# A change to a kernel

A Trainium2 kernel in raw Bass. Each change is traced through the code before it is run; then its result is given, and at the end why.

## The inputs

From the reference program:

~~~python
D_MODEL = 1024
BATCH = 1
SEQ = 256
DEPTH = 1
DEC_BATCH = 8
DEC_SEQ = 8
PAST_LEN = 2048
PAGE_SIZE = 128
N_META = 16
HA_HEADS = 4
HA_DK = 128
HA_DV = 128
HA_QK = HA_HEADS * HA_DK
HA_WIDTH = HA_HEADS * HA_DV
HA_IN = 2 * HA_QK + 2 * HA_WIDTH
HA_CHUNK = 64
HB_HEADS = 8
HB_HEAD = 64
HB_WIDTH = HB_HEADS * HB_HEAD
LORA_W = 64
LORA_A = 64
LORA_G = 128
RWKV_IN = 3 * HB_WIDTH + LORA_W + LORA_A + LORA_G
D_IN = HA_IN + RWKV_IN
MIX_WIDTH = HA_WIDTH + HB_WIDTH
PEER_HEADS = 8
N_KEYS = 128
N_EXPERTS = N_KEYS * N_KEYS
D_KEY = 256
PEER_TOPK = 16
PEER_BLOCK = 256
EPS = 1e-6
GN_EPS = 64e-5
kernel_name = 'hymba_hgrn2_rwkv7_peer_step'
_drawn_inputs = setup_inputs
def setup_inputs(seed: int = 0) -> dict:
    key = jax.random.key(seed)
    ks = iter(jax.random.split(key, 40))
    nrm = lambda shape, scale: scale * jax.random.normal(next(ks), shape, jnp.float32)
    return {
        'x_prompt': nrm((BATCH, SEQ, D_MODEL), 1.0),
        'x_sample': nrm((DEC_BATCH, DEC_SEQ, D_MODEL), 1.0),
        'state_hgrn': nrm((DEPTH, DEC_BATCH, HA_HEADS, HA_DK, HA_DV), 0.5),
        'state_rwkv': nrm((DEPTH, DEC_BATCH, HB_HEADS, HB_HEAD, HB_HEAD), 0.3),
        'state_shift': nrm((DEPTH, DEC_BATCH, RWKV_IN), 1.0),
        'meta_tokens': nrm((N_META, D_MODEL), 1.0),
        'norm1': 1.0 + nrm((DEPTH, D_MODEL), 0.02),
        'w_in': nrm((DEPTH, D_MODEL, D_IN), D_MODEL ** -0.5),
        'lb_theta': nrm((DEPTH + 1, HA_QK), 0.3),
        'hgrn_norm': 1.0 + nrm((DEPTH, HA_WIDTH), 0.02),
        'mu_shift': jax.random.uniform(next(ks), (DEPTH, RWKV_IN), jnp.float32),
        'w0': jax.random.uniform(next(ks), (DEPTH, HB_WIDTH), jnp.float32, -5.0, 0.5),
        'w_w2': nrm((DEPTH, LORA_W, HB_WIDTH), 0.05),
        'a0': nrm((DEPTH, HB_WIDTH), 0.1),
        'a_w2': nrm((DEPTH, LORA_A, HB_WIDTH), 0.05),
        'g_w2': nrm((DEPTH, LORA_G, HB_WIDTH), LORA_G ** -0.5),
        'k_k': 0.85 + nrm((DEPTH, HB_WIDTH), 0.05),
        'k_a': 1.0 + nrm((DEPTH, HB_WIDTH), 0.05),
        'r_k': nrm((DEPTH, HB_WIDTH), 0.1),
        'ln_w': 1.0 + nrm((DEPTH, HB_WIDTH), 0.02),
        'ln_b': nrm((DEPTH, HB_WIDTH), 0.01),
        'w_out': nrm((DEPTH, MIX_WIDTH, D_MODEL), 0.5 * MIX_WIDTH ** -0.5),
        'norm2': 1.0 + nrm((DEPTH, D_MODEL), 0.02),
        'peer_wq': nrm((DEPTH, D_MODEL, PEER_HEADS * D_KEY), D_MODEL ** -0.5),
        'peer_keys': nrm((DEPTH, 2, N_KEYS, D_KEY // 2), (D_KEY // 2) ** -0.5),
        'peer_u': nrm((DEPTH, N_EXPERTS, D_MODEL), D_MODEL ** -0.5),
        'peer_v': nrm((DEPTH, N_EXPERTS, D_MODEL), 0.5),
        'norm_f': 1.0 + nrm((D_MODEL,), 0.02),
    }
def setup_inputs(seed=0):
    import zlib
    import numpy as np
    out = dict(_drawn_inputs(seed))
    spreads = {}
    factors = {'hgrn_norm': 3.094, 'ln_w': 3.539, 'ln_b': 15.288, 'norm_f': 9.692}
    for name, (base, spread) in spreads.items():
        noise = np.random.default_rng([zlib.crc32(name.encode()), seed]).standard_normal(out[name].shape)
        drawn = base * np.exp(spread * noise) if base else spread * noise
        out[name] = jnp.asarray(drawn.astype(out[name].dtype))
    for name, factor in factors.items():
        out[name] = (out[name] * factor).astype(out[name].dtype)
    return out
~~~

## The kernel

This version passes the check below. Parts that the changes do not touch are left out, as marked.

~~~python
from contextlib import ExitStack
import numpy as np
import concourse.bass as bass
from concourse import mybir
ALU = mybir.AluOpType
ACT = mybir.ActivationFunctionType
AX = mybir.AxisListType.X
F32 = mybir.dt.float32
F32R = mybir.dt.float32r
U32 = mybir.dt.uint32
P = 128
D = 1024
KD = D // P
META, SEQ, NS, LS = 16, 256, 8, 8
PROMPT = META + SEQ
SAMP0 = 288
C = SAMP0 + NS * LS
TW = [128, 128, C - 256]
HA, HB, HN = 4, 8, 64
FB = 14
# ... lines 21 to 25 left out
NMASK = 12
(M_ID, M_BU, M_BL, M_EU, M_SU, M_IU, M_TBU, M_TBL, M_TIU, M_HI, M_HO, M_B64) = range(NMASK)
def shape_constants():
# ... lines 29 to 45 left out
    col = np.arange(C)
# ... lines 47 to 60 left out
    misc = np.concatenate([restart, seq9, np.broadcast_to(np.arange(P, dtype=np.float32), (P, P)),
                           np.broadcast_to(pat.reshape(1, 288), (P, 288)), sum_h, sum_r, spread8.reshape(P, 4 * P)], axis=1)
    return m, np.ascontiguousarray(misc.astype(np.float32))
NMISC = C + 9 + P + 288 + 28 + 4 * P
def build_program(nc, inp, out):
    with ExitStack() as whole:
        names = [0]
        def sem(name):
            names[0] += 1
            return whole.enter_context(nc.semaphore(f"{name}_{names[0]}"))
        links = [0]
        dve_chain = sem("dve_chain")
        def linker(eng, s):
            def link(ins):
                links[0] += 1
                ins.then_inc(s, 1)
                eng.wait_ge(s, links[0])
            return link
        class Mem:
            def __init__(self):
                self.ctx = ExitStack()
            def sb(self, name, shape, dt=F32):
                names[0] += 1
                return self.ctx.enter_context(nc.sbuf_tensor(f"{name}_{names[0]}", shape, dt))
            def ps(self, name, shape):
                names[0] += 1
                return self.ctx.enter_context(nc.psum_tensor(f"{name}_{names[0]}", shape, F32))
            def free(self):
                self.ctx.close()
        base = Mem()
        ident = base.sb("identity", [P, P])
        iota = base.sb("iota", [P, P])
# ... lines 93 to 97 left out
        masks = mask_mem.sb("masks", [P, NMASK, P])
        misc = mask_mem.sb("misc", [P, NMISC])
        restart = misc[:, 0:C]
        seq9 = misc[:, C:C + 9]
        pat16 = misc[:, C + 9 + P:C + 9 + P + 144]
        pat8 = misc[:, C + 9 + P + 144:C + 9 + P + 288]
        own = C + 9 + P + 288
# ... lines 105 to 110 stand in the diff
        mix_mem = Mem()
        mixT = mix_mem.sb("mixT", [P, 8, C])
        zb_mem = Mem()
        zbT = zb_mem.sb("zbT", [P, FB, 289 + 9 * NS])
        za_mem = Mem()
        qT = za_mem.sb("qT", [P, HA, C])
        fT = za_mem.sb("fT", [P, HA, C])
        kT = za_mem.sb("kT", [P, HA, C])
# ... lines 119 to 157 stand in the diff
                        act.wait_ge(sq_done, i)
# ... lines 159 to 243 stand in the diff
                        act.activation(sig[:, n % 2, 0], pz[:, bank, 0:C], ACT.Sigmoid).then_inc(z_act, 1)
                    elif kind == "f":
                        act.activation(sig[:, n % 2, 0], pz[:, bank, 0:C], ACT.Sigmoid)
                        act.activation(sig[:, n % 2, 1], pz[:, bank, 0:C], ACT.Sigmoid, scale=-1.0).then_inc(z_act, 1)
                    else:
                        act.activation(zbT[:, i, 1:289], pz[:, bank, 0:288], ACT.Copy)
                        act.activation(zbT[:, i, 289:361].rearrange("p (s l) -> p s l", l=9)[:, :, 1:9],
                                       pz[:, bank, 288:C].rearrange("p (s l) -> p s l", l=8),
                                       ACT.Copy).then_inc(z_act, 1)
# ... lines 253 to 278 stand in the diff
                        dve.tensor_tensor(dst[:, i], pz[:, bank, 0:C], sig[:, n % 2, 0], ALU.mult).then_inc(z_dve, 1)
                    else:
                        dve.tensor_scalar(fT[:, i], sig[:, n % 2, 0], lbt[:, 1, i:i + 1], lbt[:, 0, i:i + 1],
                                          ALU.mult, ALU.add)
                        dve.tensor_scalar(kT[:, i], sig[:, n % 2, 1], lbt[:, 1, i:i + 1], None,
                                          ALU.mult).then_inc(z_dve, 1)
        t2.free()
# ... lines 286 to 311 left out
        with nc.Block() as block:
            @block.gpsimd
            def _(pool):
                pool.memset(prod16[:], 0.0).then_inc(prod_zero, 1)
                pool.memset(prod8[:], 0.0).then_inc(prod_zero, 1)
                pool.memset(suf16[:], 1.0).then_inc(prod_zero, 1)
                pool.memset(suf8[:], 1.0).then_inc(prod_zero, 1)
# ... lines 319 to 402 left out
            def _(act):
                for i in range(3):
                    act.wait_ge(kt_full, i + 1)
                    act.activation(ktok[0:TW[i], i], psK[0:TW[i]], ACT.Copy).then_inc(kt_free, 1)
# ... lines 407 to 409 left out
        s_mem = Mem()
        sts = s_mem.sb("sts", [P, NCH, HA, P])
        sth = s_mem.sb("sth", [P, NS, HA, P])
        stn = s_mem.sb("stn", [P, NS, HA, P])
        vexp = s_mem.sb("vexp", [P, 2, NS, P])
        osq = s_mem.sb("osq", [P, HA, C])
        rsh = s_mem.sb("rsh", [8, 2, 1, C])
# ... lines 417 to 425 stand in the diff
                sp.dma_start(sth[:], inp["state_h"]).then_inc(hs_in, 16)
                sp.wait_ge(st_ready, NCH)
                sp.dma_start(out["hgrn_p"], sts[:, NCH - 1]).then_inc(hst_out, 16)
                sp.wait_ge(st_ready, NCH + 2 * HA)
                sp.dma_start(out["hgrn_s"], stn[:]).then_inc(hst_out, 16)
                sp.wait_ge(hst_out, 32)
            @block.tensor
            def _(pe):
                for c in range(NCH):
                    if c >= 4:
                        pe.wait_ge(kv_free, c - 3)
# ... lines 437 to 475 left out
            def _(pool):
                for h in range(HA):
                    if h >= 2:
                        pool.wait_ge(kv_full, NCH + 2 * (h - 1))
                    pool.tensor_tensor(vexp[0:96, h % 2], vtok[0:96, 2, h:h + 1, :].to_broadcast([96, NS, P]),
                                       seq9[0:96, 0:NS].unsqueeze(2).to_broadcast([96, NS, P]), ALU.mult) \
                        .then_inc(vexp_ready, 1)
            @block.vector
            def _(dve):
                for c in range(NCH):
# ... lines 486 to 494 left out
                    ins.then_inc(st_ready, 1)
                    dve.wait_ge(st_ready, c + 1)
                    dve.sem_inc(kv_free, 1)
                dve.wait_ge(hs_in, 16)
                for h in range(HA):
                    for g in range(2):
                        n = NCH + 2 * h + g
                        dve.wait_ge(kv_full, n + 1)
                        for s in range(4):
                            ins = dve.scalar_tensor_tensor(out=stn[:, 4 * g + s, h], in0=sth[:, 4 * g + s, h],
                                                           scalar=f8[:, h, 4 * g + s:4 * g + s + 1],
                                                           in1=kv[:, n % 4, P * s:P * s + P], op0=ALU.mult, op1=ALU.add)
# ... lines 507 to 520 stand in the diff
            @block.scalar
            def _(act):
                for h in range(HA):
                    act.wait_ge(o_full, h + 1)
                    act.activation(osq[:, h], po[:, h, 0:C], ACT.Square).then_inc(sq_ready, 1)
                act.wait_ge(ms_full, 1)
                act.activation(rsh[0:8, 0, 0], kv[0:8, 0, 0:C], ACT.Sqrt, bias=epsc[0:8, 0:1], scale=1.0 / P) \
                    .then_inc(rt_h, 1)
# ... lines 529 to 569 left out
            def _(sp):
                sp.dma_start(lora[:], inp["lora"].rearrange("p (a f) -> p a f", a=2)).then_inc(lora_in, 16)
                sp.wait_ge(sh_done, 2)
                sp.dma_start(out["shift"], sh_out[:]).then_inc(shout, 16)
                sp.wait_ge(shout, 16)
            @block.gpsimd
            def _(pool):
                pool.memset(ARx[64:128, :, 0::2], 0.0).then_inc(zeroed, 1)
                pool.wait_ge(zeroed, 1)
                pool.memset(ARx[0:64, :, 1::2], 0.0).then_inc(zeroed, 1)
                pool.wait_ge(zeroed, 2)
                pool.memset(bk[:], 0.0).then_inc(zeroed, 1)
                pool.memset(vr[:], 0.0).then_inc(zeroed, 1)
                pool.tensor_copy(sh_out[:, :, 0:1], zbT[:, :, PROMPT:PROMPT + 1]).then_inc(sh_done, 1)
                pool.tensor_copy(sh_out[:, :, 1:1 + NS], samp(zbT)[:, :, :, 8]).then_inc(sh_done, 1)
# ... lines 585 to 669 left out
                    dve.scalar_tensor_tensor(out=zm[:, f, 0:SAMP0], in0=zm[:, f, 0:SAMP0], scalar=col("mu", f),
                                             in1=zbT[:, f, 1:289], op0=ALU.mult, op1=ALU.add)
                    dve.scalar_tensor_tensor(out=zs8(zm)[:, f], in0=zs8(zm)[:, f], scalar=col("mu", f),
                                             in1=samp(zbT)[:, f, :, 1:9], op0=ALU.mult, op1=ALU.add).then_inc(zm_done, 1)
# ... lines 674 to 757 left out
        for i, q, name, _, _, _, who in ops:
# ... lines 759 to 762 left out
        with nc.Block() as block:
            @block.tensor
            def _(pe):
                for i in range(3):
                    w, cs = TW[i], slice(P * i, P * i + TW[i])
                    first = order6.index((i, 0, "N2"))
                    for n in range(NSC):
# ... lines 770 to 775 left out
                        bank = pb6[:, n % 8]
                        if n < 8:
                            j, kind = divmod(n, 2)
# ... lines 779 to 805 left out
            def _(dve):
                dn = 0
                for i in range(3):
# ... lines 809 to 814 left out
                    for n in range(NSC):
                        dve.wait_ge(sc_full, NSC * i + n + 1)
                        bank = pb6[0:w, n % 8, :, 0:w]
                        j, kind = divmod(n, 2)
# ... lines 819 to 877 left out
        with nc.Block() as block:
            @block.sync
            def _(sp):
                sp.dma_start(ss[:], inp["state_r"]).then_inc(rs_in, 16)
                sp.wait_ge(st_done, 5)
                sp.dma_start(out["rwkv_p"], st[:, 0]).then_inc(rst_out, 16)
                sp.wait_ge(ns_free, 4)
                sp.dma_start(out["rwkv_s"], ss[:]).then_inc(rst_out, 16)
            @block.gpsimd
            def _(pool):
                pool.memset(xb[:], 0.0).then_inc(z7, 1)
                pool.memset(ub[:], 0.0).then_inc(z7, 1)
                for h in range(HB):
                    if h >= 2:
                        pool.wait_ge(spread_used, h - 1)
                    pool.tensor_tensor(uv[0:96, h % 2, 1], vr[0:96, 2, hv(h)].unsqueeze(1).to_broadcast([96, 9, HN]),
                                       seq9[0:96].unsqueeze(2).to_broadcast([96, 9, HN]), ALU.mult).then_inc(spread, 1)
# ... lines 895 to 1035 left out
            def _(act):
# ... lines 1037 to 1044 left out
                act.activation(ub[0:96], psU[0:96], ACT.Copy).then_inc(u_ready, 1)
                act.wait_ge(y_full, 5)
                act.activation(yT[:, :, 256:C], psY[:, 0:384].rearrange("p (j t) -> p j t", j=4), ACT.Copy).then_inc(y_taken, 1)
# ... lines 1048 to 1051 left out
        m9 = Mem()
        wo = m9.sb("wo", [P, 8, D])
        x1 = m9.sb("x1", [P, 3, D])
        xn9 = m9.sb("xn9", [P, 3, D])
        rs9 = m9.sb("rs9", [P, 16])
        r8 = m9.sb("r8", [8, 2, C])
        ps9 = Mem()
# ... lines 1059 to 1069 stand in the diff
            @block.sync
# ... lines 1071 to 1083 stand in the diff
                    return pe.matmul(pmix[0:TW[i], 2 * i + g], mixT[:, f, P * i:P * i + TW[i]],
                                     wo[:, f, 512 * g:512 * g + 512], start=f == 0, stop=f == 7)
                for j in range(4):
                    if j >= 2:
                        pe.wait_ge(c_ready, j - 1)
# ... lines 1089 to 1095 stand in the diff
                    if f == 0:
                        pe.wait_ge(c_ready, 4)
                        pe.wait_ge(ysq_ready, 4)
                        for j in range(4):
                            ins = pe.matmul(pstat[0:8, 0, 0:C], row_sum_r(j), ysq[:, j], start=j == 0, stop=j == 3)
                        ins.then_inc(var_full, 1)
                    if f == 1:
                        pe.wait_ge(inv_ready, 1)
                        for j in range(4):
                            if j >= 2:
                                pe.wait_ge(y_scaled, j - 1)
                            pe.matmul(pstat[:, j % 2, 0:C], spread8(j), r8[:, 1], start=True, stop=True).then_inc(spread_full, 1)
                def transposes(i):
                    w = TW[i]
                    pe.wait_ge(rn9, i + 1)
                    for n in range(KD * i, KD * i + KD):
                        if n == 0:
                            pe.wait_ge(y_scaled, 4)
                        if n % 4 == 0 and n >= 8:
                            pe.wait_ge(xl_done, n // 4 - 1)
                        ins = pe.transpose(ptr[:, n // 4 % 2, n % 4, 0:w], xn9[0:w, i, P * (n % KD):P * (n % KD) + P],
                                           ident[0:w, 0:w])
                        if n % 4 == 3:
                            ins.then_inc(tr9_full, 1)
                for i in range(3):
                    for f in range(4, 8):
# ... lines 1122 to 1128 stand in the diff
                    if i:
                        transposes(i - 1)
                transposes(2)
            @block.scalar
            def _(act):
                for j in range(4):
                    act.wait_ge(c_ready, j + 1)
                    act.activation(ysq[:, j], yc[:, j], ACT.Square).then_inc(ysq_ready, 1)
                act.wait_ge(var_full, 1)
                act.activation(r8[:, 0], pstat[0:8, 0, 0:C], ACT.Sqrt, bias=epsc[0:8, 1:2], scale=1.0 / HN).then_inc(sd_ready, 1)
                def root(i):
                    w = TW[i]
                    act.wait_ge(x1_ready, i + 1)
# ... lines 1142 to 1145 left out
                def high(i):
                    for n in range(KD * i, KD * i + KD):
                        if n % 4 == 0:
                            act.wait_ge(tr9_full, n // 4 + 1)
                        for a, b, c0 in KEEP[i]:
                            ins = act.activation(xh[:, n % KD, c0:c0 + b - a], ptr[:, n // 4 % 2, n % 4, a:b], ACT.Copy,
                                                 scale=col("norm2", n % KD))
                        if n % 4 == 3:
                            ins.then_inc(xh_done, 1)
# ... lines 1155 to 1158 left out
            def _(dve):
                link = linker(dve, dve_chain)
                for j in range(4):
                    dve.wait_ge(mu_full, j + 1)
                    dve.scalar_tensor_tensor(out=yc[:, j], in0=pstat[:, j % 2, 0:C], scalar=-1.0 / HN, in1=yT[:, j],
                                             op0=ALU.mult, op1=ALU.add).then_inc(c_ready, 1)
                dve.wait_ge(sd_ready, 1)
                dve.reciprocal(r8[:, 1], r8[:, 0]).then_inc(inv_ready, 1)
                for j in range(4):
                    dve.tensor_scalar(yc[:, j], yc[:, j], col("ln_w", j), None, ALU.mult)
                    ins = dve.tensor_scalar(bonusT[:, j], bonusT[:, j], col("ln_b", j), None, ALU.add)
                link(ins)
                for j in range(4):
                    dve.wait_ge(spread_full, j + 1)
                    dve.tensor_tensor(yc[:, j], yc[:, j], pstat[:, j % 2, 0:C], ALU.mult).then_inc(y_scaled, 1)
                dve.wait_ge(y_scaled, 4)
# ... lines 1175 to 1181 stand in the diff
                    dve.tensor_tensor(x1[0:w, i], x1[0:w, i], pmix[0:w, 2 * i:2 * i + 2].rearrange("p a b -> p (a b)"),
                                      ALU.add).then_inc(x1_ready, 1)
                    dve.wait_ge(rt9, i + 1)
                    dve.reciprocal(rs9[0:w, 6 + i:7 + i], rs9[0:w, 3 + i:4 + i]).then_inc(rc9, 1)
                    dve.wait_ge(rc9, i + 1)
                    dve.tensor_scalar(xn9[0:w, i], x1[0:w, i], rs9[0:w, 6 + i:7 + i], None, ALU.mult).then_inc(rn9, 1)
                def low(i):
                    for n in range(KD * i, KD * i + KD):
                        if n % 4 == 0:
                            dve.wait_ge(xh_done, n // 4 + 1)
# ... lines 1192 to 1260 left out
        with nc.Block() as block:
# ... lines 1262 to 1287 left out
            def _(pool):
                pool.memset(hflat[:, CLEAN:DIRTY], 1.0).then_inc(ones_set, 1)
                def low(u, n):
                    pool.wait_ge(t_hi, n)
                    pool.tensor_tensor(wide(lo[u % 4]), raw[u // 2][:, u % 2], wide(hi[u % 4]),
                                       ALU.subtract).then_inc(lo_pool, 1)
# ... lines 1294 to 1302 left out
            def _(act):
                def high(u, landed, n, reuse=True):
                    if u % 2 == 0:
                        act.wait_ge(t_in[u // 2], landed)
                    if reuse:
                        act.wait_ge(t_mm, n - 3)
                    act.activation(wide(hi[u % 4]), raw[u // 2][:, u % 2], ACT.Copy).then_inc(t_hi, 1)
# ... lines 1310 to 1432 left out
            def _(dve):
                link = linker(dve, dve_chain)
                def low(u, n):
                    dve.wait_ge(t_hi, n)
                    dve.tensor_tensor(wide(lo[u % 4]), raw[u // 2][:, u % 2], wide(hi[u % 4]),
                                      ALU.subtract).then_inc(lo_dve, 1)
# ... lines 1439 to 1550 left out
            def _(sp):
                def step(i, first):
                    for u in range(4):
                        if not first:
                            sp.wait_ge(v_lo, 4 * i + (u - 3))
                        src = inp["v"][bass.ds(2 * i + u // 2, 1), :, 512 * (u % 2):512 * (u % 2) + 512]
                        sp.dma_start(raw[u][:], src.rearrange("b p n -> p (b n)")).then_inc(v_in[u], 16)
                step(0, True)
                with sp.Fori(1, STEPS) as i:
                    step(i, False)
# ... lines 1561 to 1604 left out
        ring.free()
        big_mem.free()
        m14 = Mem()
        oT = m14.sb("oT", [P, KD, NT])
        x2 = m14.sb("x2", [P, 3, D])
# ... lines 1610 to 1627 stand in the diff
                    act.activation(oT[:, j], acc[:, j, 0:NT], ACT.Copy).then_inc(o_taken, 1)
                for i, (c0, w) in enumerate(PT):
                    act.wait_ge(y_sum, i + 1)
                    if i:
                        act.wait_ge(sq14d, i)
                    act.activation(sq14[0:w], x2[0:w, i], ACT.Square, accum_out=rs14[0:w, i:i + 1]).then_inc(sq14d, 1)
                    act.wait_ge(sq14d, i + 1)
                    act.activation(rs14[0:w, 3 + i:4 + i], rs14[0:w, i:i + 1], ACT.Sqrt, bias=epsc[0:w, 0:1],
                                   scale=1.0 / D).then_inc(rt14, 1)
            @block.tensor
            def _(pe):
                pe.wait_ge(o_taken, KD)
                for i, (c0, w) in enumerate(PT):
                    for j in range(KD):
                        ins = pe.transpose(acc[0:w, 2 * i + j // 4, P * (j % 4):P * (j % 4) + P], oT[:, j, c0:c0 + w], ident[:])
                    ins.then_inc(y_full14, 1)
# ... lines 1644 to 1650 stand in the diff
                                      ALU.add).then_inc(y_sum, 1)
                for i, (c0, w) in enumerate(PT):
                    dve.wait_ge(rt14, i + 1)
                    link(dve.reciprocal(rs14[0:w, 6 + i:7 + i], rs14[0:w, 3 + i:4 + i]))
                    dve.scalar_tensor_tensor(out=x2[0:w, i], in0=x2[0:w, i], scalar=rs14[0:w, 6 + i:7 + i], in1=nf[0:w],
                                             op0=ALU.mult, op1=ALU.mult).then_inc(y_done, 1)
# ... lines 1657 to 1663 stand in the diff
    FEAT[_name] = NFEAT
    NFEAT += _n
_OUTS = {
    "y": (NT, D),
# ... lines 1668 to 1671 left out
    "shift": (P, FB, 1 + NS),
}
def layout(inputs):
    a = {k: np.asarray(v) for k, v in inputs.items()}
    f32 = np.float32
    rows = np.concatenate([a["meta_tokens"], a["x_prompt"][0], np.zeros((SAMP0 - PROMPT, D), f32),
# ... lines 1678 to 1684 stand in the diff
    wq = a["peer_wq"][0].reshape(KD, P, 16, P).transpose(2, 1, 0, 3)
    out = {
        "x_rows": rows.reshape(3, P, D),
# ... lines 1688 to 1695 stand in the diff
        "lora": np.concatenate([np.concatenate([a["w_w2"][0], a["a_w2"][0]], axis=0), a["g_w2"][0]], axis=1),
        "w_out": a["w_out"][0].reshape(8, P, D).transpose(1, 0, 2),
        "w_q": wq,
        "keysT": a["peer_keys"][0].transpose(2, 0, 1),
        "uT": a["peer_u"][0].reshape(NK, NK, KD, P).transpose(0, 3, 2, 1),
        "v": a["peer_v"][0].reshape(NK, NK, D),
# ... lines 1702 to 1704 left out
def kernel(**inputs):
# ... lines 1706 to 1709 left out
    inp = {k: nc.dram_tensor(f"in_{k}", v.shape, mybir.dt.from_np(v.dtype), kind="ExternalInput").ap()
# ... lines 1711 to 1726 left out
~~~

## The check

Each version is built for the chip and then run in the instruction-level simulator with its race detector on. The run must end, and the outputs must be finite and agree with the reference within bounds. A version can fail by a data race, a semaphore race, a deadlock, NaN or inf, wrong values, a read of memory that it has not written, or a refusal by the build. The simulator fills memory that was never written with NaN and refuses most reads of bytes that still belong to an earlier tile.

## Change 1, to the kernel above

~~~diff
--- before.py
+++ after.py
@@ -105,6 +105,7 @@
         row_sum_h = lambda j: misc[:, own + 6 - 2 * j:own + 14 - 2 * j]
         row_sum_r = lambda j: misc[:, own + 20 - 2 * j:own + 28 - 2 * j]
         spread8 = lambda j: misc[0:8, own + 28 + P * j:own + 28 + P * j + P]
+        rows_in, rows_out = sem("rows_in"), sem("rows_out")
         x1_dram = nc.dram_tensor("x1_scratch", [NT, D], F32).ap()
         def col(name, i=0, n=1):
             return feat[:, FEAT[name] + i:FEAT[name] + i + n]
@@ -119,39 +120,108 @@
         zoT = za_mem.sb("zoT", [P, HA, C])
         vtok = za_mem.sb("vtok", [P, 3, HA, P])
         in_mem = Mem()
-        xnT = in_mem.sb("xnT", [P, KD, C])
-        wslot = in_mem.sb("wslot", [P, 4, KD, P])
-        wzi = in_mem.sb("wzi", [P, KD, 512])
+        xnh = in_mem.sb("xnh", [P, KD, C], F32R)
+        xnl = in_mem.sb("xnl", [P, KD, C], F32R)
+        wraw = in_mem.sb("wraw", [P, 4, D])
+        whi = in_mem.sb("whi", [P, 2, D], F32R)
+        wlo = in_mem.sb("wlo", [P, 2, D], F32R)
         sig = in_mem.sb("sig", [P, 2, 2, C])
         shift0 = in_mem.sb("shift0", [P, FB, NS])
         lbt = in_mem.sb("lbt", [P, 6, HA])
-        t1 = Mem()
-        x = t1.sb("x", [P, 3, D])
-        sq = t1.sb("sq", [P, D])
-        rs = t1.sb("rs", [P, 16])
-        pst = t1.ps("pst", [P, 2, 4, P])
-        x_in, c_in = sem("x_in"), sem("c_in")
-        sq_done, rt_done, rstd_done, xn_done = (sem(n) for n in ("sq", "rt", "rstd", "xn"))
-        tr_full, tr_free = sem("tr_full"), sem("tr_free")
-        const_ready = sem("const_ready")
+        x = in_mem.sb("x", [P, 3, D])
+        norm_row = in_mem.sb("norm_row", [P, D])
+        sq = in_mem.sb("sq", [P, D])
+        rs = in_mem.sb("rs", [P, 16])
+        t2 = Mem()
+        pz = t2.ps("pz", [P, 6, 512])
+        pst = t2.ps("pst", [P, 2, 4, P])
+        tiles = [("q", i) for i in range(4)] + [("f", i) for i in range(4)] + [("o", i) for i in range(4)] + \
+                [("b", i) for i in range(FB)]
+        NF = len(tiles)
+        NZI = 4
+        ITEMS = NZI + NF
+        NBANK = 6
+        w_in_slot = [sem(f"w_in_slot{i}") for i in range(4)]
+        (norm_in, c_in, m_in, sh_in, sq_done, rt_done, rstd_done, xn_done, tr_full, tr_hi, tr_lo, const_ready,
+         w_hi, w_lo, item_done, z_act, z_dve, z_tok, a2, shift_copied) = (sem(n) for n in (
+             "norm_in", "c_in", "m_in", "sh_in", "sq_done", "rt_done", "rstd_done", "xn_done", "tr_full", "tr_hi",
+             "tr_lo", "const_ready", "w_hi", "w_lo", "item_done", "z_act", "z_dve", "z_tok", "a2", "shift_copied"))
         with nc.Block() as block:
             @block.sync
             def _(sp):
-                sp.dma_start(x[:], inp["x_rows"].rearrange("k p d -> p k d")).then_inc(x_in, 16)
-                sp.dma_start(masks[:], inp["masks"]).then_inc(c_in, 16)
-                sp.dma_start(misc[:], inp["misc"]).then_inc(c_in, 16)
+                sp.dma_start(x[:], inp["x_rows"].rearrange("k p d -> p k d")).then_inc(rows_in, 16)
+                sp.dma_start(norm_row[:], inp["norm1"].to_broadcast([P, D])).then_inc(norm_in, 16)
+                sp.dma_start(ident[:], inp["masks"][:, M_ID]).then_inc(c_in, 16)
                 sp.dma_start(feat[:], inp["feat"]).then_inc(c_in, 16)
-                sp.dma_start(ident[:], inp["masks"][:, M_ID]).then_inc(c_in, 16)
-                sp.dma_start(iota[:], inp["misc"][:, C + 9:C + 9 + P]).then_inc(c_in, 16)
+                for n in range(ITEMS):
+                    if n >= 4:
+                        sp.wait_ge(w_lo, n - 3)
+                    sp.dma_start(wraw[:, n % 4], inp["w_in"][n]).then_inc(w_in_slot[n % 4], 16)
+                    if n == 3:
+                        sp.dma_start(shift0[:], inp["shift0"]).then_inc(sh_in, 16)
+                        sp.dma_start(masks[:], inp["masks"]).then_inc(m_in, 16)
+                        sp.dma_start(misc[:], inp["misc"]).then_inc(m_in, 16)
+                        sp.dma_start(iota[:], inp["misc"][:, C + 9:C + 9 + P]).then_inc(m_in, 16)
+                sp.wait_ge(m_in, 48)
             @block.gpsimd
             def _(pool):
                 pool.memset(epsc[:, 0:1], EPS).then_inc(const_ready, 1)
                 pool.memset(epsc[:, 1:2], GN_EPS).then_inc(const_ready, 1)
                 pool.memset(epsc[:, 2:3], 0.0).then_inc(const_ready, 1)
                 pool.memset(zbT[:, :, 0:1], 0.0).then_inc(const_ready, 1)
+            @block.tensor
+            def _(pe):
+                pe.wait_ge(c_in, 32)
+                for n in range(6):
+                    i, g = divmod(n, 2)
+                    if g == 0:
+                        pe.wait_ge(xn_done, i + 1)
+                    if n >= 2:
+                        pe.wait_ge(tr_lo, n - 1)
+                    for j in range(4):
+                        ins = pe.transpose(pst[:, g, j, :], x[:, i, 512 * g + P * j:512 * g + P * j + P], ident[:])
+                    ins.then_inc(tr_full, 1)
+                pe.wait_ge(tr_hi, 6)
+                for m in range(NZI):
+                    pe.wait_ge(w_hi, m + 1)
+                    for a, b in ((xnh, whi), (xnl, whi), (xnh, wlo)):
+                        if m == 0 and a is xnl:
+                            pe.wait_ge(tr_lo, 6)
+                        if b is wlo:
+                            pe.wait_ge(w_lo, m + 1)
+                        for i in range(3):
+                            for k in range(2):
+                                ins = pe.matmul(pz[0:TW[i], i, :], a[:, 2 * m + k, P * i:P * i + TW[i]],
+                                                b[:, m % 2, 512 * k:512 * k + 512], start=m == 0 and b is whi and a is xnh
+                                                and k == 0, stop=m == NZI - 1 and b is wlo and k == 1)
+                    ins.then_inc(item_done, 1)
+                for n in range(NF):
+                    m, bank = NZI + n, (n + 3) % NBANK
+                    if n >= NBANK:
+                        if n - NBANK < 12:
+                            pe.wait_ge(z_dve, n - NBANK + 1)
+                        else:
+                            pe.wait_ge(z_act, n - NBANK + 1)
+                    elif n >= 3:
+                        pe.wait_ge(z_tok, n - 2)
+                    pe.wait_ge(w_hi, m + 1)
+                    for k in range(KD):
+                        for a in (xnh, xnl):
+                            pe.matmul(pz[:, bank, 0:C], whi[:, m % 2, P * k:P * k + P], a[:, k], start=k == 0 and a is xnh,
+                                      stop=False)
+                    pe.wait_ge(w_lo, m + 1)
+                    for k in range(KD):
+                        ins = pe.matmul(pz[:, bank, 0:C], wlo[:, m % 2, P * k:P * k + P], xnh[:, k], start=False,
+                                        stop=k == KD - 1)
+                    ins.then_inc(item_done, 1)
             @block.scalar
             def _(act):
-                act.wait_ge(x_in, 16)
+                def high(m):
+                    act.wait_ge(w_in_slot[m % 4], 16 * (m // 4 + 1))
+                    if m >= 2:
+                        act.wait_ge(item_done, m - 1)
+                    act.activation(whi[:, m % 2], wraw[:, m % 4], ACT.Copy).then_inc(w_hi, 1)
+                act.wait_ge(rows_in, 16)
                 act.wait_ge(const_ready, 4)
                 for i in range(3):
                     if i:
@@ -159,85 +229,24 @@
                     act.activation(sq[:], x[:, i], ACT.Square, accum_out=rs[:, i:i + 1]).then_inc(sq_done, 1)
                 act.wait_ge(sq_done, 3)
                 act.activation(rs[:, 3:6], rs[:, 0:3], ACT.Sqrt, bias=epsc[:, 0:1], scale=1.0 / D).then_inc(rt_done, 1)
-            @block.vector
-            def _(dve):
-                dve.wait_ge(rt_done, 1)
-                dve.reciprocal(rs[:, 6:9], rs[:, 3:6]).then_inc(rstd_done, 1)
-                dve.wait_ge(rstd_done, 1)
-                for i in range(3):
-                    dve.tensor_scalar(x[:, i], x[:, i], rs[:, 6 + i:7 + i], None, ALU.mult).then_inc(xn_done, 1)
-                dve.wait_ge(c_in, 80)
-                for i in range(3):
-                    for j in range(KD):
-                        n = KD * i + j
-                        if n % 4 == 0:
-                            dve.wait_ge(tr_full, n // 4 + 1)
-                        w = TW[i]
-                        ins = dve.tensor_scalar(xnT[:, j, P * i:P * i + w], pst[:, n // 4 % 2, n % 4, 0:w],
-                                                col("norm1", j), None, ALU.mult)
-                        if n % 4 == 3:
-                            ins.then_inc(tr_free, 1)
-            @block.tensor
-            def _(pe):
-                pe.wait_ge(c_in, 80)
-                for n in range(3 * KD):
-                    i, j = divmod(n, KD)
-                    if j == 0:
-                        pe.wait_ge(xn_done, i + 1)
-                    if n % 4 == 0 and n >= 8:
-                        pe.wait_ge(tr_free, n // 4 - 1)
-                    ins = pe.transpose(pst[:, n // 4 % 2, n % 4, :], x[:, i, P * j:P * j + P], ident[:])
-                    if n % 4 == 3:
-                        ins.then_inc(tr_full, 1)
-        t1.free()
-        tiles = [("q", i) for i in range(4)] + [("f", i) for i in range(4)] + [("o", i) for i in range(4)] + \
-                [("b", i) for i in range(FB)]
-        NF = len(tiles)
-        t2 = Mem()
-        pz = t2.ps("pz", [P, 8, 512])
-        w_in_slot = [sem(f"w_in_slot{i}") for i in range(4)]
-        zi_in, sh_in = sem("zi_in"), sem("sh_in")
-        z_full, z_act, z_dve, z_tok, a2, shift_copied = (
-            sem(n) for n in ("z_full", "z_act", "z_dve", "z_tok", "a2", "shift_copied"))
-        with nc.Block() as block:
-            @block.sync
-            def _(sp):
-                sp.dma_start(wzi[:], inp["w_zi"]).then_inc(zi_in, 16)
-                sp.dma_start(shift0[:], inp["shift0"]).then_inc(sh_in, 16)
-                for n in range(NF):
-                    if n >= 4:
-                        sp.wait_ge(z_full, 3 + n - 3)
-                    sp.dma_start(wslot[:, n % 4], inp["w_tiles"][n]).then_inc(w_in_slot[n % 4], 16)
-            @block.tensor
-            def _(pe):
-                pe.wait_ge(zi_in, 16)
-                for i in range(3):
-                    for k in range(KD):
-                        ins = pe.matmul(pz[0:TW[i], i, :], xnT[:, k, P * i:P * i + TW[i]], wzi[:, k, :],
-                                        start=k == 0, stop=k == KD - 1)
-                    ins.then_inc(z_full, 1)
-                for n in range(NF):
-                    bank = (n + 3) % 8
-                    if n >= 5:
-                        m = n - 8
-                        if m < 0:
-                            pe.wait_ge(z_tok, n - 4)
-                        elif m < 12:
-                            pe.wait_ge(z_dve, m + 1)
-                        else:
-                            pe.wait_ge(z_act, m + 1)
-                    pe.wait_ge(w_in_slot[n % 4], 16 * (n // 4 + 1))
-                    for k in range(KD):
-                        ins = pe.matmul(pz[:, bank, 0:C], wslot[:, n % 4, k], xnT[:, k],
-                                        start=k == 0, stop=k == KD - 1)
-                    ins.then_inc(z_full, 1)
-            @block.scalar
-            def _(act):
                 act.wait_ge(a2, 1)
                 act.activation(lbt[:, 2:4], lbt[:, 0:2], ACT.Exp).then_inc(a2, 1)
-                for n, (kind, i) in enumerate(tiles):
-                    bank = (n + 3) % 8
-                    act.wait_ge(z_full, 4 + n)
+                high(0)
+                for n in range(6):
+                    i, g = divmod(n, 2)
+                    act.wait_ge(tr_full, n + 1)
+                    act.activation(xnh[:, 4 * g:4 * g + 4, P * i:P * i + TW[i]], pst[:, g, :, 0:TW[i]],
+                                   ACT.Copy).then_inc(tr_hi, 1)
+                high(1)
+                for m in range(2, ITEMS + 2):
+                    if m < ITEMS:
+                        high(m)
+                    n = m - 2 - NZI
+                    if n < 0:
+                        continue
+                    kind, i = tiles[n]
+                    bank = (n + 3) % NBANK
+                    act.wait_ge(item_done, NZI + n + 1)
                     if kind in "qfo" and n >= 2:
                         act.wait_ge(z_dve, n - 1)
                     if kind in "qo":
@@ -253,26 +262,53 @@
             @block.vector
             def _(dve):
                 link = linker(dve, dve_chain)
+                def low(m):
+                    dve.wait_ge(w_hi, m + 1)
+                    if m >= 2:
+                        dve.wait_ge(item_done, m - 1)
+                    dve.tensor_tensor(wlo[:, m % 2], wraw[:, m % 4], whi[:, m % 2], ALU.subtract).then_inc(w_lo, 1)
+                dve.wait_ge(c_in, 32)
                 th0, th1 = col("theta0", 0, 4), col("theta1", 0, 4)
                 link(dve.tensor_tensor(lbt[:, 0], th0, th1, ALU.max))
                 dve.tensor_tensor(lbt[:, 1], th0, lbt[:, 0], ALU.subtract)
                 link(dve.tensor_tensor(lbt[:, 2], th1, lbt[:, 0], ALU.subtract))
                 link(dve.tensor_copy(lbt[:, 0], lbt[:, 1]))
                 dve.tensor_copy(lbt[:, 1], lbt[:, 2]).then_inc(a2, 1)
-                dve.wait_ge(sh_in, 16)
-                dve.tensor_copy(zbT[:, :, 289:361].rearrange("p f (s l) -> p f s l", l=9)[:, :, :, 0],
-                                shift0[:]).then_inc(shift_copied, 1)
+                dve.wait_ge(rt_done, 1)
+                dve.reciprocal(rs[:, 6:9], rs[:, 3:6]).then_inc(rstd_done, 1)
+                dve.wait_ge(rstd_done, 1)
+                dve.wait_ge(norm_in, 16)
+                for i in range(3):
+                    dve.scalar_tensor_tensor(out=x[:, i], in0=x[:, i], scalar=rs[:, 6 + i:7 + i], in1=norm_row[:],
+                                             op0=ALU.mult, op1=ALU.mult).then_inc(xn_done, 1)
+                for n in range(6):
+                    i, g = divmod(n, 2)
+                    dve.wait_ge(tr_hi, n + 1)
+                    dve.tensor_tensor(xnl[:, 4 * g:4 * g + 4, P * i:P * i + TW[i]], pst[:, g, :, 0:TW[i]],
+                                      xnh[:, 4 * g:4 * g + 4, P * i:P * i + TW[i]], ALU.subtract).then_inc(tr_lo, 1)
+                low(0)
+                low(1)
                 dve.wait_ge(a2, 2)
                 link(dve.tensor_tensor(lbt[:, 4], lbt[:, 2], lbt[:, 3], ALU.add))
                 link(dve.reciprocal(lbt[:, 5], lbt[:, 4]))
                 link(dve.tensor_tensor(lbt[:, 0], lbt[:, 2], lbt[:, 5], ALU.mult))
                 link(dve.tensor_scalar(lbt[:, 1], lbt[:, 0], -1.0, 1.0, ALU.mult, ALU.add))
-                for i in range(3):
-                    dve.wait_ge(z_full, i + 1)
-                    dve.tensor_copy(vtok[0:TW[i], i], pz[0:TW[i], i, :].rearrange("p (h e) -> p h e", e=P)) \
-                        .then_inc(z_tok, 1)
-                for n, (kind, i) in enumerate(tiles[:12]):
-                    bank = (n + 3) % 8
+                dve.wait_ge(sh_in, 16)
+                dve.tensor_copy(zbT[:, :, 289:361].rearrange("p f (s l) -> p f s l", l=9)[:, :, :, 0],
+                                shift0[:]).then_inc(shift_copied, 1)
+                for m in range(2, ITEMS + 2):
+                    if m < ITEMS:
+                        low(m)
+                    n = m - 2 - NZI
+                    if n == -1:
+                        dve.wait_ge(item_done, NZI)
+                        for i in range(3):
+                            dve.tensor_copy(vtok[0:TW[i], i], pz[0:TW[i], i, :].rearrange("p (h e) -> p h e", e=P)) \
+                                .then_inc(z_tok, 1)
+                    if not 0 <= n < 12:
+                        continue
+                    kind, i = tiles[n]
+                    bank = (n + 3) % NBANK
                     dve.wait_ge(z_act, n + 1)
                     if kind in "qo":
                         dst = qT if kind == "q" else zoT
@@ -417,9 +453,9 @@
         ps4 = Mem()
         kv = ps4.ps("kv", [P, 4, 512])
         po = ps4.ps("po", [P, HA, 512])
-        hs_in, vexp_ready, kv_full, kv_free, st_ready, o_full, sq_ready, ms_full, rt_h, inv_made, hst_out, inv_full = (
+        hs_in, vexp_ready, kv_full, kv_free, st_ready, o_full, sq_ready, ms_full, rt_h, inv_made, gated, hst_out, inv_full = (
             sem(n) for n in ("hs_in", "vexp_ready", "kv_full", "kv_free", "st_ready", "o_full",
-                             "sq_ready", "ms_full", "rt_h", "inv_made", "hst_out", "inv_full"))
+                             "sq_ready", "ms_full", "rt_h", "inv_made", "gated", "hst_out", "inv_full"))
         with nc.Block() as block:
             @block.sync
             def _(sp):
@@ -507,14 +543,13 @@
                         ins.then_inc(st_ready, 1)
                         dve.wait_ge(st_ready, n + 1)
                         dve.sem_inc(kv_free, 1)
-                link = linker(dve, dve_chain)
+                for h in range(HA):
+                    dve.wait_ge(o_full, h + 1)
+                    dve.scalar_tensor_tensor(out=zoT[:, h], in0=po[:, h, 0:C], scalar=col("hgrn_norm", h),
+                                             in1=zoT[:, h], op0=ALU.mult, op1=ALU.mult).then_inc(gated, 1)
                 dve.wait_ge(rt_h, 1)
                 dve.reciprocal(rsh[0:8, 1, 0], rsh[0:8, 0, 0]).then_inc(inv_made, 1)
-                for h in range(HA):
-                    dve.wait_ge(o_full, h + 1)
-                    ins = dve.scalar_tensor_tensor(out=zoT[:, h], in0=po[:, h, 0:C], scalar=col("hgrn_norm", h),
-                                                   in1=zoT[:, h], op0=ALU.mult, op1=ALU.mult)
-                link(ins)
+                dve.wait_ge(gated, HA)
                 for h in range(HA):
                     dve.wait_ge(inv_full, h + 1)
                     dve.tensor_tensor(mixT[:, h], zoT[:, h], kv[:, h, 0:C], ALU.mult)
@@ -1059,11 +1094,11 @@
         pmix = ps9.ps("pmix", [P, 6, 512])
         ptr = ps9.ps("ptr", [P, 2, 4, P])
         pstat = ptr[:].rearrange("p a b c -> p a (b c)")
-        wo_in = [sem(f"wo_in{g}") for g in range(4)]
-        (mu_full, c_ready, ysq_ready, var_full, sd_ready, mix_ready, x1_in, mix_full, x1_ready, sq9d, rt9, rc9, rn9,
-         tr9_full, xh_done, xl_done, x1_saved, inv_ready, y_scaled, spread_full) = (sem(n) for n in (
-             "mu_full", "c_ready", "ysq_ready", "var_full", "sd_ready", "mix_ready", "x1_in", "mix_full", "x1_ready",
-             "sq9d", "rt9", "rc9", "rn9", "tr9_full", "xh_done", "xl_done", "x1_saved",
+        wo_in = [16 * (len(range(g, ITEMS, 4)) + 1) for g in range(4)]
+        (mu_full, c_ready, ysq_ready, var_full, sd_ready, mix_ready, mix_full, x1_ready, sq9d, rt9, rc9, rn9,
+         tr9_full, xh_done, xl_done, inv_ready, y_scaled, spread_full) = (sem(n) for n in (
+             "mu_full", "c_ready", "ysq_ready", "var_full", "sd_ready", "mix_ready", "mix_full", "x1_ready",
+             "sq9d", "rt9", "rc9", "rn9", "tr9_full", "xh_done", "xl_done",
              "inv_ready", "y_scaled", "spread_full"))
         KEEP = [[(META, P, 0)], [(0, P, P - META)], [(0, 16, 240), (32, 96, 256)]]
         with nc.Block() as block:
@@ -1071,13 +1106,13 @@
             def _(sp):
                 sp.wait_ge(rst_out, 32)
                 for g in range(4):
-                    sp.dma_start(wo[:, 2 * g:2 * g + 2], inp["w_out"][:, 2 * g:2 * g + 2]).then_inc(wo_in[g], 16)
-                sp.dma_start(x1[:], inp["x_rows"].rearrange("k p d -> p k d")).then_inc(x1_in, 16)
+                    sp.dma_start(wo[:, 2 * g:2 * g + 2], inp["w_out"][:, 2 * g:2 * g + 2]).then_inc(w_in_slot[g], 16)
+                sp.dma_start(x1[:], inp["x_rows"].rearrange("k p d -> p k d")).then_inc(rows_in, 16)
                 for i in range(3):
                     sp.wait_ge(x1_ready, i + 1)
                     for a, b, c0 in KEEP[i]:
-                        sp.dma_start(x1_dram[c0:c0 + b - a], x1[a:b, i]).then_inc(x1_saved, 16)
-                sp.wait_ge(x1_saved, 64)
+                        sp.dma_start(x1_dram[c0:c0 + b - a], x1[a:b, i]).then_inc(rows_out, 16)
+                sp.wait_ge(rows_out, 64)
             @block.tensor
             def _(pe):
                 def product(i, g, f):
@@ -1089,7 +1124,7 @@
                     pe.matmul(pstat[:, j % 2, 0:C], masks[:, M_B64], yT[:, j], start=True, stop=True).then_inc(mu_full, 1)
                 for f in range(4):
                     if f % 2 == 0:
-                        pe.wait_ge(wo_in[f // 2], 16)
+                        pe.wait_ge(w_in_slot[f // 2], wo_in[f // 2])
                     for i in range(3):
                         for g in range(2):
                             product(i, g, f)
@@ -1122,7 +1157,7 @@
                         if i == 0:
                             pe.wait_ge(mix_ready, f - 3)
                             if f % 2 == 0:
-                                pe.wait_ge(wo_in[f // 2], 16)
+                                pe.wait_ge(w_in_slot[f // 2], wo_in[f // 2])
                         for g in range(2):
                             ins = product(i, g, f)
                     ins.then_inc(mix_full, 1)
@@ -1175,7 +1210,7 @@
                 link(dve.tensor_tensor(yc[:], yc[:], bonusT[:], ALU.add))
                 for j in range(4):
                     dve.tensor_tensor(mixT[:, 4 + j], yc[:, j], gT[:, j], ALU.mult).then_inc(mix_ready, 1)
-                dve.wait_ge(x1_in, 16)
+                dve.wait_ge(rows_in, 32)
                 def add_and_scale(i):
                     w = TW[i]
                     dve.wait_ge(mix_full, i + 1)
@@ -1610,18 +1645,18 @@
         nf = m14.sb("nf", [P, D])
         sq14 = m14.sb("sq14", [P, D])
         rs14 = m14.sb("rs14", [P, 16])
-        x2_in, o_taken, y_full14, y_sum, sq14d, rt14, y_done, y_out = (
-            sem(n) for n in ("x2_in", "o_taken", "y_full14", "y_sum", "sq14d", "rt14", "y_done", "y_out"))
+        o_taken, y_full14, y_sum, sq14d, rt14, y_done = (
+            sem(n) for n in ("o_taken", "y_full14", "y_sum", "sq14d", "rt14", "y_done"))
         with nc.Block() as block:
             @block.sync
             def _(sp):
                 for i, (c0, w) in enumerate(PT):
-                    sp.dma_start(x2[0:w, i], x1_dram[c0:c0 + w]).then_inc(x2_in, 16)
-                sp.dma_start(nf[:], inp["norm_f"].to_broadcast([P, D])).then_inc(x2_in, 16)
+                    sp.dma_start(x2[0:w, i], x1_dram[c0:c0 + w]).then_inc(rows_in, 16)
+                sp.dma_start(nf[:], inp["norm_f"].to_broadcast([P, D])).then_inc(rows_in, 16)
                 for i, (c0, w) in enumerate(PT):
                     sp.wait_ge(y_done, i + 1)
-                    sp.dma_start(out["y"][c0:c0 + w], x2[0:w, i]).then_inc(y_out, 16)
-                sp.wait_ge(y_out, 48)
+                    sp.dma_start(out["y"][c0:c0 + w], x2[0:w, i]).then_inc(rows_out, 16)
+                sp.wait_ge(rows_out, 64 + 48)
             @block.scalar
             def _(act):
                 for j in range(KD):
@@ -1644,7 +1679,7 @@
             @block.vector
             def _(dve):
                 link = linker(dve, dve_chain)
-                dve.wait_ge(x2_in, 64)
+                dve.wait_ge(rows_in, 96)
                 for i, (c0, w) in enumerate(PT):
                     dve.wait_ge(y_full14, i + 1)
                     dve.tensor_tensor(x2[0:w, i], x2[0:w, i], acc[0:w, 2 * i:2 * i + 2].rearrange("p a b -> p (a b)"),
@@ -1657,7 +1692,7 @@
         ps13.free()
         m14.free()
         base.free()
-_LAYOUT = [("norm1", 8), ("norm2", 8), ("theta0", 4), ("theta1", 4), ("hgrn_norm", 4), ("mu", FB), ("w0", 4),
+_LAYOUT = [("norm2", 8), ("theta0", 4), ("theta1", 4), ("hgrn_norm", 4), ("mu", FB), ("w0", 4),
            ("a0", 4), ("k_k", 4), ("k_a", 4), ("r_k", 4), ("ln_w", 4), ("ln_b", 4)]
 FEAT, NFEAT = {}, 0
 for _name, _n in _LAYOUT:
@@ -1678,7 +1713,7 @@
                            a["x_sample"].reshape(-1, D), np.zeros((3 * P - C, D), f32)])
     w_in = a["w_in"][0].reshape(KD, P, 30, P).transpose(2, 1, 0, 3)
     cols = lambda v: v.reshape(-1, P).T
-    parts = {"norm1": a["norm1"][0], "norm2": a["norm2"][0], "theta0": a["lb_theta"][0], "theta1": a["lb_theta"][1],
+    parts = {"norm2": a["norm2"][0], "theta0": a["lb_theta"][0], "theta1": a["lb_theta"][1],
              "hgrn_norm": a["hgrn_norm"][0], "mu": a["mu_shift"][0], "w0": a["w0"][0], "a0": a["a0"][0],
              "k_k": a["k_k"][0], "k_a": a["k_a"][0], "r_k": a["r_k"][0], "ln_w": a["ln_w"][0], "ln_b": a["ln_b"][0]}
     masks, misc = shape_constants()
@@ -1688,8 +1723,9 @@
         "masks": masks,
         "misc": misc,
         "feat": np.concatenate([cols(parts[n]) for n, _ in _LAYOUT], axis=1),
-        "w_zi": a["w_in"][0][:, 1024:1536].reshape(KD, P, 512).transpose(1, 0, 2),
-        "w_tiles": np.concatenate([w_in[0:8], w_in[12:16], w_in[16:30]]),
+        "norm1": a["norm1"].reshape(1, D),
+        "w_in": np.concatenate([a["w_in"][0][:, 1024:1536].reshape(4, 2, P, 512).transpose(0, 2, 1, 3).reshape(4, P, D),
+                                w_in[0:8].reshape(8, P, D), w_in[12:30].reshape(18, P, D)]),
         "shift0": a["state_shift"][0].reshape(NS, FB, P).transpose(2, 1, 0),
         "state_h": a["state_hgrn"][0].transpose(2, 0, 1, 3),
         "state_r": a["state_rwkv"][0].reshape(NS, 4, 2, HN, HN).transpose(2, 4, 1, 0, 3).reshape(P, 4, NS, HN),
~~~

### Trace

1. The hunks in order.
 - Setup: semaphores `rows_in` and `rows_out` are added.
 - First block: the normalise block and the projection block merge. `xnT`, `wslot`, `wzi` become F32R pairs `xnh`/`xnl` and `whi`/`wlo`, with raw ring `wraw`. PSUM becomes `pz` (6 banks) plus `pst` (2). `norm_row` carries norm1.
 - ACT and DVE bodies: `high(m)` and `low(m)` split weights, and bank is `(n + 3) % NBANK`.
 - HGRN output: the gating of `zoT` from `po` moves ahead of `rt_h`, with semaphore `gated`.
 - Output projection: `wo` loads reuse `w_in_slot`; `x1_in`/`x1_saved` become `rows_in`/`rows_out`.
 - Last block: `x2_in`/`y_out` become the same two.
 - Layout: norm1 leaves `feat`; `w_in` becomes 30 items of [P, D].

2. Space. New `in_mem` bytes per partition: 11264 + 11264 + 16384 + 8192 + 8192 + 5632 + 448 + 96 + 12288 + 4096 + 4096 + 64 = 82016. The old `in_mem` plus `t1` was 66656, so growth is 15360. The visible other tensors (masks 6144, misc 5268, mixT 11264, zbT 20216, four za tensors 22528, vtok 6144) make 71564. The total is near 154 KB plus the base tensors, under 208 KiB. PSUM is 6 + 2 = 8 banks. Semaphores: the first block goes from 21 to 26 including `rows_*`, `gated` adds one, and eight go later, so the count falls by two.

3. Does the prologue lock? DVE needs `c_in` 32 (ident, feat), then gives `a2`. ACT does the squares, the sqrt, `rt_done`, waits `a2` 1, does Exp and `high(0)`, then waits `tr_full`. DVE waits `rt_done`, `norm_in`, scales `x`, and gives `xn_done`. PE transposes n=0, 1; n=2 waits `tr_lo` 1. ACT copies bank g to `xnh` (`tr_hi`), then DVE subtracts under `dve.wait_ge(tr_hi, n + 1)`. PE's reuse wait on `tr_lo` covers both readers, so `pst` is ordered.

4. Is the weight ring ordered? `wraw[:, n % 4]` for n=4 waits `w_lo` 1, after low(0), which follows high(0). `whi[:, m % 2]` is overwritten after `item_done >= m - 1`, when item m-2 is done; PE had waited `w_lo` m-1 for that item, so low(m-2)'s reads of `whi` are over as well. The slot wait `16 * (m // 4 + 1)` has one DMA in flight per slot.

5. Banks. Token product: banks 0 to 2, start only at m=0, `xnh`·`whi`, k=0; stop at m=3, `wlo`, k=1. Tile n=0 uses bank 3; n=3 uses bank 0 and waits `z_tok` 1; n=5 waits `z_tok` 3; n=6 returns to bank 3 and waits `z_dve` 1; n=17 waits `z_dve` 12; n=18 returns to tile 12's bank and waits `z_act` 13; n=25 waits `z_act` 20. Each names the previous user's last reader.

6. Loop deadlock? At m=5 DVE runs low(5) (`w_hi` 6, `item_done` 4), then gives `z_tok`. At m=6 ACT's high(6) needs `item_done` 5, which is tile 0 and needs only `w_hi` 5 and `w_lo` 5. At a middle trip m=14, item 12 (tile 8) needs `z_dve` 3, given at DVE's m=8. The last trip, m=31, consumes tile 25 under `item_done` 30. No cycle appears.

7. Values. Items 0 to 3 hold [P, 2, 512], matching `a[:, 2 * m + k]` and `512 * k`. Tiles w_in[0:8] and [12:30] give 26 in order q, f, o, b. hi·hi + lo·hi + hi·lo omits only lo·lo. Padding rows of x are zeros and the sqrt has EPS. `shift0`, `masks`, `misc`, `iota` and `norm_row` each have a full-count wait. The F32R split is a form the kernel already uses.

8. Reused semaphores. Slots see 8, 8, 7, 7 weight loads, so `wo_in` is 144, 144, 128, 128. `rows_in` goes 16, 32, then 32 + 4·16 = 96. `rows_out` goes 64 (KEEP has four pieces), then 112. These waits all take the full sum, and each earlier sum was awaited in its own block.

9. HGRN gating. DVE now runs `dve.wait_ge(o_full, h + 1)` and then reads `in0=po[:, h, 0:C]`. ACT runs `act.wait_ge(o_full, h + 1)` and then `act.activation(osq[:, h], po[:, h, 0:C], ACT.Square)`. Both read bank h of `po` over all partitions. What orders them? Before, `dve.wait_ge(rt_h, 1)` stood ahead: `rt_h` follows `ms_full`, then ACT's Sqrt in its queue behind all four Squares and `sq_ready`. That order is gone. The new `gated` is incremented by DVE and awaited by DVE; nothing printed in the ACT body awaits it, and DVE no longer waits on `rt_h` before the reads.

10. Is read against read harmless? No write is involved, so no byte is at risk in the classic sense. The Trainium skill's page on PSUM says ScalarE and VectorE touching one bank × quadrant at once raise a collision, reads against reads included, with wrong data. After the last `stn` update, DVE and ACT can be released by the same `o_full` 1 increment. PE's emission order is left out, so the overlap on one schedule is not proved, but no printed line forbids it.

11. Rest of that block: `dve.wait_ge(gated, HA)` covers the `zoT` reads, and the reciprocal after gating still has `rt_h`; `o_full` does not depend on it, so no deadlock.

12. Weighing: the merged first block closes everywhere. The one opened order is ACT and DVE on `po` bank h, a PSUM bank conflict by the chip's rule. Whether the race detector counts two reads is the remaining doubt. The forecast leans to a bank conflict in the HGRN output block, with a pass as the close alternative.

Verdict before the run: it fails with a data race (chance of passing: 46 in 100).

### Result

The version failed with a data race.

~~~text
PsumBankConflict: PSUM bank conflict (core 0): Activation READ(po_88) and the earlier DVE READ(po_88) both use PSUM bank 4, partitions 0-31, and nothing orders them: the earlier instruction is DVE instruction #228 and engine Activation is only synchronized with DVE instructions through #211.
Prior Instruction I-1898 : DVE TensorScalarPtr wait:S[o_full_94]>=1 out=[dt.float32@zoT_17_set:[[1408, 128], [1, 352]]] in=[dt.float32@po_88_set:[[2048, 128], [1, 352]], dt.float32@feat_4_set+16:[[62, 128], [1, 1]], dt.float32@zoT_17_set:[[1408, 128], [1, 352]]] op0=AluOpType.mult reverse0=False op1=AluOpType.mult reverse1=False apply_transpose=False is_tensor_scalar_addr=False is_scalar_tensor_tensor=True is_tensor_tensor_scan=False negate_second_output=False  update:S[gated_99]++1
Current Instruction I-1919 : ACT Activation wait:S[o_full_94]>=1 out=[dt.float32@osq_85_set:[[1408, 128], [1, 352]]] in=[dt.float32@po_88_set:[[2048, 128], [1, 352]], 0, 1, 0] func=ActivationFunctionType.Square  update:S[sq_ready_95]++1
~~~

## Trying a fix

Step 9 found this fault. DVE #228 is the first gating read: `o_full_94` at 1, so h = 0 and `po_88` bank 4. Activation's Square of that bank knows DVE only through #211. Waiting for `sq_ready` restores the order per head and keeps gating before `rt_h`.

~~~diff
--- before.py
+++ after.py
@@ -545,5 +545,5 @@
                         dve.sem_inc(kv_free, 1)
                 for h in range(HA):
-                    dve.wait_ge(o_full, h + 1)
+                    dve.wait_ge(sq_ready, h + 1)
                     dve.scalar_tensor_tensor(out=zoT[:, h], in0=po[:, h, 0:C], scalar=col("hgrn_norm", h),
                                              in1=zoT[:, h], op0=ALU.mult, op1=ALU.mult).then_inc(gated, 1)
~~~

Square h increments `sq_ready` on completion and itself waits for `o_full` h + 1, so the new wait orders both the product and the ACT read before DVE's read. ACT needs nothing from DVE before its four Squares, so no cycle appears, and no semaphore or byte is added. The later blocks and the final values, which the stopped run may have hidden, are the remaining risk; their printed counts close. Chance of passing: 88 in 100.

The patched version passed the check.

The run confirms that order on `sq_ready` closes the fault and that no later fault was hidden; the patched version was not run on a chip. The patch cures it: on each head's bank it puts DVE's read after ACT's, and on different heads the two may still overlap. In the forecast, "ACT needs nothing from DVE before its four Squares" guesses at PE's left-out lines before `o_full`: the printed ACT lines show only no direct wait on DVE.

## Why change 1 failed

The deciding rule is in the message and on the Trainium skill's PSUM page: two engines on one bank and quadrant collide, reads against reads included. By that page a chip that overlaps them raises an error and mostly returns wrong data; the overlap itself is not run. Before the change, `dve.wait_ge(rt_h, 1)` ahead of the gating kept its reads behind all four Squares.

The trace in hindsight. The forecast was right, though with a chance of 46 it was close to even. Steps 9 and 10 decided it, and both hold.

The doubt in step 12, whether two reads count, is settled for the checker: it reports READ against READ. Step 10's open point, PE's emission order in left-out lines, did not matter to the checker, which asks for an ordering.

Step 8's full sums of `rows_in` and `rows_out` rest on `PT` having three entries, which the constants 96 and 64 + 48 imply. Step 7's remark on the split as an existing form leans partly on lines left out. The patched version keeps all of that code and passed.

To carry over. When a PSUM read is moved ahead of a wait on one engine, check whether that wait was what kept another engine's access to the same bank and quadrant apart; two reads of one bank and quadrant by ScalarE and VectorE need an order too.
